# A change to a kernel

A Trainium2 kernel in raw Bass. Each change is traced through the code before it is run; then its result is given, and at the end why.

## The inputs

From the reference program:

~~~python
D_MODEL = 1024
BATCH = 1
SEQ = 1024
DEPTH = 1
N_MEM = 256
HEAD_DIM = 64
BLOCK = 128
WINDOW = 128
WIN_HEADS = 4
WIN_KV_HEADS = 2
DIFF_HEADS = 4
DIFF_QK_DIM = 64
DIFF_V_DIM = 2 * DIFF_QK_DIM
RWKV_HEADS = 4
RWKV_HEAD = 64
W_LORA = 64
A_LORA = 64
G_LORA = 128
X_HEADS = 4
X_HEAD_DIM = 128
D_FF = -(-8 * D_MODEL // (3 * 256)) * 256
RMS_EPS = 1e-6
GN_EPS = 64e-5
WIN_WIDTH = WIN_HEADS * HEAD_DIM
DIFF_WIDTH = DIFF_HEADS * DIFF_V_DIM
RWKV_WIDTH = RWKV_HEADS * RWKV_HEAD
MIX_WIDTH = WIN_WIDTH + DIFF_WIDTH + RWKV_WIDTH
RWKV_IN = 3 * RWKV_WIDTH + W_LORA + A_LORA + G_LORA
IN_SIZES = (WIN_WIDTH, WIN_KV_HEADS * HEAD_DIM, WIN_KV_HEADS * HEAD_DIM,
            2 * DIFF_HEADS * DIFF_QK_DIM, 2 * DIFF_HEADS * DIFF_QK_DIM, DIFF_WIDTH, RWKV_IN)
IN_WIDTH = sum(IN_SIZES)
RWKV_SIZES = (RWKV_WIDTH, RWKV_WIDTH, RWKV_WIDTH, W_LORA, A_LORA, G_LORA)
kernel_name = 'hybrid_parallel_heads_bidir_encoder'
f32 = jnp.float32
~~~

The reference program's inputs, by name, type and shape:

~~~text
x: float32 [1, 1024, 1024]
mem: float32 [1, 256, 1024]
norm_mix: float32 [1, 1024]
w_in: float32 [1, 1024, 3072]
win_sink: float32 [1, 4]
diff_lq1: float32 [1, 64]
diff_lk1: float32 [1, 64]
diff_lq2: float32 [1, 64]
diff_lk2: float32 [1, 64]
diff_subln: float32 [1, 128]
rwkv_conv: float32 [1, 3, 1024]
rwkv_w0: float32 [1, 2, 256]
rwkv_w_up: float32 [1, 2, 64, 256]
rwkv_a0: float32 [1, 2, 256]
rwkv_a_up: float32 [1, 2, 64, 256]
rwkv_g_up: float32 [1, 128, 256]
rwkv_k_k: float32 [1, 256]
rwkv_k_a: float32 [1, 256]
rwkv_r_k: float32 [1, 4, 64]
rwkv_ln_g: float32 [1, 256]
rwkv_ln_b: float32 [1, 256]
w_out: float32 [1, 1024, 1024]
norm_cross: float32 [1, 1024]
norm_mem: float32 [1024]
x_wq: float32 [1, 1024, 512]
x_wkv: float32 [1, 1024, 1024]
x_wo: float32 [1, 512, 1024]
norm_ffn: float32 [1, 1024]
ffn_w_gu: float32 [1, 1024, 5632]
ffn_w_down: float32 [1, 2816, 1024]
norm_final: float32 [1024]
~~~

## The kernel

This version passes the check below. Parts that the changes do not touch are left out, as marked.

~~~python
import math
from contextlib import ExitStack
import concourse.bass as bass
from concourse import mybir
F32 = mybir.dt.float32
F32R = mybir.dt.float32r
ALU = mybir.AluOpType
ACT = mybir.ActivationFunctionType
AX_X = mybir.AxisListType.X
P = 128
D = 1024
T = 1024
NT = T // P
# ... lines 14 to 23 left out
C = 64
NCH = T // C
LEVELS = [2, 4, 8, 16, 32]
E05 = math.exp(-0.5)
LAM_INIT = 0.8 - 0.6 * math.exp(-0.3 * 0)
FF_ITERS = DFF // PW
C_ID = 0
C_ONES = 128
# ... lines 32 to 37 left out
def build(nc, io):
    out = io["out"]
    ctx = ExitStack()
    with ctx:
        base = 16512
        def at(name, kib, shape, dt=F32):
            return nc.alloc_sbuf_tensor_at(name, [P] + list(shape), dt, offset=base + int(kib * 1024))
        arena_end = 207.8
        ctx.enter_context(nc.sbuf_tensor("arena", [P, int(arena_end * 256)], F32))
        WH = at("WH", 0, [NW, PK, PW], F32R)
# ... lines 48 to 55 stand in the diff
        HL = at("HL", 76, [KD, T], F32R)
        MIX = at("MIX", 108, [8, T])
        BQ = at("BQ", 140, [4, T])
        BK = at("BK", 156, [4, T])
        BV = at("BV", 172, [NT, 512])
# ... lines 61 to 63 left out
        E_ = at("E_", 124, [4, T])
        TAB = at("TAB", 188, [1920])
        AT_ = at("AT_", 195.5, [T])
        OB = at("OB", 199.5, [2, NT, 128])
        KST = at("KST", 0, [2, 2, T], F32R)
        QST = at("QST", 16, [2, 2, 2, 2 * P], F32R)
        CIN = at("CIN", 140, [8, T + 2])
        QW = at("QW", 173, [4, T], F32R)
        KW = at("KW", 189, [2, 2, T], F32R)
        AV = at("AV", 132, [NT, 128])
# ... lines 74 to 89 stand in the diff
                self.bank = 4 * i
                self.G = at(n + "G", b, [2, 4, 2, P])
                self.PAD = at(n + "PAD", b + 8, [2, 2, 2, P])
                self.QQ = at(n + "QQ", b + 12, [2, 4, P])
                self.RH = at(n + "RH", b + 16, [4, 2, C])
                self.LT = at(n + "LT", b + 18, [4, P])
                self.XX = at(n + "XX", b + 20, [4, P])
                self.WU = at(n + "WU", b + 22, [4, 2, C])
                self.BT = at(n + "BT", 132 + 2 * i, [4, C])
# ... lines 99 to 108 stand in the diff
        AL = at("AL", 124, [4, T], F32R)
        XN2 = at("XN2", 172, [2, D])
        QC = at("QC", 180, [4, T])
        KM = at("KM", 196, [4, MEM])
        VM = at("VM", 200, [2, 512])
# ... lines 114 to 122 left out
        PS = ctx.enter_context(nc.psum_tensor("PS", [P, 8, 512], F32))
        def sem(name):
            return ctx.enter_context(nc.semaphore(name))
        ID = CN[:, C_ID:C_ID + 128]
        ONES = CN[:, C_ONES:C_ONES + 128]
        I64 = CN[:, C_I64:C_I64 + 64]
# ... lines 129 to 134 stand in the diff
        CO = SM[:, 80:96]
        HS, HR = SM[:, 96:104], SM[:, 104:112]
        WM, WSUM, WSNK, WR = (SM[:, c:c + 6] for c in (332, 338, 344, 350))
        CM, CL, CR = (SM[:, c:c + 8] for c in (356, 364, 372))
        MS, MR = SM[:, 268:270], SM[:, 270:272]
        FS, FR = SM[:, 272:280], SM[:, 280:288]
# ... lines 141 to 144 left out
        PTC_CONV, PTC_W0, PTC_A0, PTC_KK, PTC_KA, PTC_RK, PTC_LNG, PTC_LNB = 0, 24, 28, 32, 34, 36, 38, 40
        def col(i):
            return PT[:, i:i + 1]
        raw_full = [sem(f"raw_full{i}") for i in range(NRAW)]
        w_hi, w_lo, w_used = sem("w_hi"), sem("w_lo"), sem("w_used")
        consts_in, vecs_in, tab_in = sem("consts_in"), sem("vecs_in"), sem("tab_in")
# ... lines 151 to 155 left out
        def slab(w, c0, rows=D):
# ... lines 157 to 182 left out
        job_evac = sem("job_evac")
        NJ = len(proj_cols)
# ... lines 185 to 188 left out
        for kind, _ in jobs2:
# ... lines 190 to 194 left out
        for kind, _ in jobs2:
# ... lines 196 to 203 left out
        sq_done, hs_done, hstd, hn_done, ht_done, hm_evac = (sem(k) for k in ("sq_done", "hs_done", "hstd", "hn_done", "ht_done", "hm_evac"))
        lam_s, lam_e = sem("lam_s"), sem("lam_e")
        k_staged, q_staged = sem("k_staged"), sem("q_staged")
        wb_in, qw_lo, w_qk, w_nm, w_exp, w_p, w_tr, w_pt, w_pv, w_mix = (
            sem(k) for k in ("wb_in", "qw_lo", "w_qk", "w_nm", "w_exp", "w_p", "w_tr", "w_pt", "w_pv", "w_mix"))
        NWU = 2 * NT
# ... lines 210 to 213 left out
        pads, r_conv, r_vt, r_vte, r_sq, r_kn, r_std, r_act, r_kk = (
            sem(k) for k in ("pads", "r_conv", "r_vt", "r_vte", "r_sq", "r_kn", "r_std", "r_act", "r_kk"))
        r_z, r_sig, r_c, r_exp, r_pre, r_scm, r_eh = (sem(k) for k in ("r_z", "r_sig", "r_c", "r_exp", "r_pre", "r_scm", "r_eh"))
        g_pe, g_act, g_dve, g_pool = ([sem(f"{k}{i}") for i in range(2)] for k in ("g_pe", "g_act", "g_dve", "g_pool"))
        pad_zero, masks_in = sem("pad_zero"), sem("masks_in")
        pad_done = [sem("pad_done0"), sem("pad_done1")]
        c_mm, c_z, y_mm, y_add = sem("c_mm"), sem("c_z"), sem("y_mm"), sem("y_add")
        p_rk, p_mm, p_cen, p_sq, p_std, p_bon, p_y = (sem(k) for k in ("p_rk", "p_mm", "p_cen", "p_sq", "p_std", "p_bon", "p_y"))
# ... lines 222 to 226 left out
        NPR = NT // 2
        LV = len(LEVELS)
        G_PE, G_ACT, G_DVE, G_POOL = 8 + 2 * LV + 2, 3 + LV + 1, 5 + LV + 1, 1 + LV
# ... lines 230 to 235 left out
        def _(sp):
            def load(p):
                w, r0, c0 = pieces[p]
                if p >= NRAW:
                    sp.wait_ge(w_hi, p - NRAW + 1)
                    sp.wait_ge(w_lo, p - NRAW + 1)
                sp.dma_start(RAW[:, p % NRAW], w[r0:r0 + PK * P, c0:c0 + PW].rearrange("(k p) c -> p k c", p=P)
                             ).then_inc(raw_full[p % NRAW], 16)
            sp.dma_start(XT[:, 0], io["x"][0, 0:P, :]).then_inc(n1.full[0], 16)
            sp.dma_start(GB[:, :], io["norm_mix"][0:1, :].broadcast_to([P, D])).then_inc(gain_in["mix"], 16)
            sp.dma_start(CN[:, :], io["consts"]).then_inc(consts_in, 16)
            sp.dma_start(XT[:, 1], io["x"][0, P:2 * P, :]).then_inc(n1.full[1], 16)
            for p in range(NRAW):
                load(p)
            for tt in range(2, NT):
                sp.wait_ge(n1.xn, tt - 1)
                sp.dma_start(XT[:, tt % 2], io["x"][0, tt * P:(tt + 1) * P, :]).then_inc(n1.full[tt % 2], 16)
            for p in range(NRAW, 4 * NJ):
# ... lines 254 to 260 stand in the diff
            sp.wait_ge(mix_hi, 8)
            sp.dma_start(GBM[:, :], io["norm_mem"].rearrange("(a d) -> a d", a=1).broadcast_to([P, D])).then_inc(gain_in["mem"], 16)
            for tt in range(2):
                sp.dma_start(MX[:, tt], io["mem"][0, tt * P:(tt + 1) * P, :]).then_inc(nm.full[tt], 16)
            sp.dma_start(GBC[:, :], io["norm_cross"][0:1, :].broadcast_to([P, D])).then_inc(gain_in["cross"], 16)
            for p in range(4 * NJ + NRAW, N_LIN + NRAW):
                load(p)
            sp.wait_ge(c_lo, NT)
            sp.dma_start(GBF[:, :], io["norm_ffn"][0:1, :].broadcast_to([P, D])).then_inc(gain_in["ffn"], 16)
            sp.dma_start(GBL[:, :], io["norm_final"].rearrange("(a d) -> a d", a=1).broadcast_to([P, D])).then_inc(gain_in["final"], 16)
            for p in range(N_LIN + NRAW, len(pieces)):
                load(p)
            for tt in range(NT):
                sp.wait_ge(l_o, tt + 1)
                sp.dma_start(out[0, tt * P:(tt + 1) * P, :], FO[:, tt % 2]).then_inc(out_done[tt % 2], 16)
            for s in out_done:
                sp.wait_ge(s, 8 * NT)
        @block.gpsimd
        def _(pool):
            chain = [0]
            def link(ins):
                chain[0] += 1
                ins.then_inc(pool_chain, 1)
                pool.wait_ge(pool_chain, chain[0])
            pool.dma_start(VROWS[0:24, :], io["rwkv_conv"][0].rearrange("j (c p) -> (j c) p", p=P)).then_inc(vecs_in, 16)
            pool.dma_start(VROWS[24:28, :], io["rwkv_w0"][0].rearrange("d (c p) -> (d c) p", p=P)).then_inc(vecs_in, 16)
            pool.dma_start(VROWS[28:32, :], io["rwkv_a0"][0].rearrange("d (c p) -> (d c) p", p=P)).then_inc(vecs_in, 16)
            pool.dma_start(VROWS[32:34, :], io["rwkv_k_k"].rearrange("l (c p) -> (l c) p", p=P)).then_inc(vecs_in, 16)
            pool.dma_start(VROWS[34:36, :], io["rwkv_k_a"].rearrange("l (c p) -> (l c) p", p=P)).then_inc(vecs_in, 16)
# ... lines 290 to 297 stand in the diff
            for i, k in enumerate(("diff_lq1", "diff_lk1", "diff_lq2", "diff_lk2")):
                pool.dma_start(LQ[i], io[k].broadcast_to([P, 64])).then_inc(vecs_in, 16)
            def lo(p):
                pool.wait_ge(w_hi, p + 1)
                pool.tensor_tensor(WL[:, p % NW], RAW[:, p % NRAW], WH[:, p % NW].bitcast(F32), ALU.subtract).then_inc(w_lo, 1)
            for p in range(24):
                lo(p)
            pool.dma_start(TAB[:, :], io["dist"]).then_inc(tab_in, 16)
            pool.wait_ge(w_used, 24)
            pool.wait_ge(w_lo, 24)
            pool.wait_ge(job_evac, 24)
# ... lines 309 to 311 left out
            for h in range(4):
                if h >= 2:
                    pool.wait_ge(qk_done, 16 * (h - 1))
                for c in range(2):
                    same, other = slice(64 * c, 64 * c + 64), slice(64 - 64 * c, 128 - 64 * c)
                    ins = stage(KST[same, h % 2, c, :], KST[other, h % 2, c, :], BK[same, h, :])
                ins.then_inc(k_staged, 1)
                for g in range(4):
# ... lines 320 to 322 left out
                    for c in range(2):
                        same, other = slice(64 * c, 64 * c + 64), slice(64 - 64 * c, 128 - 64 * c)
                        src = BQ[same, h, 2 * P * g:2 * P * (g + 1)]
                        link(stage(QST[same, n % 2, 0, c, :], QST[same, n % 2, 1, c, :], src))
# ... lines 327 to 349 stand in the diff
                ins.then_inc(pad_zero, 1)
                lvl = C_LT[d]
                for m in range(NPR):
                    n = NPR * d + m
                    for i, sl in enumerate(slots):
                        pool.wait_ge(g_pe[i], G_PE * n)
                        pool.wait_ge(g_dve[i], G_DVE * n + 2)
# ... lines 357 to 359 left out
                        pool.tensor_tensor(qt, qt, ID.unsqueeze(1).broadcast_to([P, 4, P]), ALU.subtract).then_inc(g_pool[i], 1)
                        pool.tensor_tensor(sl.LT[:, :, :].rearrange("p u (c k) -> p u c k", c=2), sl.G[:, 0, :, 0, :].rearrange("p u (c k) -> p u c k", c=2),
                                           CN[:, lvl + 64:lvl + 128].unsqueeze(1).unsqueeze(1).broadcast_to([P, 4, 2, C]), ALU.mult).then_inc(g_pool[i], 1)
                    for l in range(1, LV):
                        for i, sl in enumerate(slots):
                            pool.wait_ge(g_pe[i], G_PE * n + 9 + 2 * (l - 1))
                            m0 = lvl + 64 * (l + 1)
                            pool.tensor_tensor(sl.LT[:, :, :].rearrange("p u (c k) -> p u c k", c=2), sl.G[:, 0, :, 0, :].rearrange("p u (c k) -> p u c k", c=2),
                                               CN[:, m0:m0 + 64].unsqueeze(1).unsqueeze(1).broadcast_to([P, 4, 2, C]), ALU.mult).then_inc(g_pool[i], 1)
# ... lines 369 to 373 left out
        def _(act):
            chain = [0]
            done_hi = [0]
            def link(ins):
                chain[0] += 1
                ins.then_inc(act_chain, 1)
                act.wait_ge(act_chain, chain[0])
# ... lines 381 to 407 left out
            def evac_proj(j):
# ... lines 409 to 411 left out
                for i in range(4):
                    ct, half = i // 2, i % 2
                    t0 = half * 512
# ... lines 415 to 426 left out
                    elif c0 == AQ0:
                        for hp in range(2):
                            rows = slice(64 * hp, 64 * hp + 64)
                            a = act.activation(QW[rows, 2 * ct + hp, t0:t0 + 512], bank[i][rows], ACT.Copy, scale=0.125)
                        a.then_inc(job_evac, 1)
                    elif i < 2:
                        t0 = i * 512
# ... lines 434 to 460 left out
            def d_evac(h):
                for b in range(2):
                    act.wait_ge(ht_done, 2 * h + b + 1)
                    act.activation(MIX[:, h, b * 512:b * 512 + 512], PS[:, 7, :], ACT.Copy).then_inc(hm_evac, 1)
            d_exp(0)
            d_exp(1)
            for u in range(32):
                h, qb = u // 8, u % 8
                for b in range(2):
# ... lines 470 to 472 left out
                    act.activation(AT_[:, b * 512:b * 512 + 512], PS[:, 4 + b, :], ACT.Copy).then_inc(at_evac, 1)
# ... lines 474 to 478 left out
                act.activation(OB[:, h % 2, qb, :], PS[:, 6, 0:128], ACT.Copy, scale=CO[:, 4 * (u % 2):4 * (u % 2) + 1]).then_inc(o_evac, 1)
# ... lines 480 to 485 left out
            d_square(3)
            d_std(3)
            d_evac(3)
            act.wait_ge(qk_done, 64)
# ... lines 490 to 495 stand in the diff
                for g in range(2):
                    c = 2 * (u % 3) + g
                    act.activation(WP_[:, u % 3, g, 0:nk * P], WP_[:, u % 3, g, 0:nk * P], ACT.Exp, bias=WM[:, c:c + 1], accum_out=WSUM[:, c:c + 1])
                snk = WSNK[:, 2 * (u % 3):2 * (u % 3) + 2]
                act.activation(snk, snk, ACT.Exp).then_inc(w_exp, 1)
            def w_out_evac(u):
                qb, kv, _, _ = window(u)
                act.wait_ge(w_pv, u + 1)
                act.activation(MIX[:, 4 + kv, qb * P:(qb + 1) * P], PS[:, 6 + u % 2, 0:P], ACT.Copy).then_inc(w_mix, 1)
            w_exps(0)
            w_exps(1)
            for u in range(NWU):
                _, _, _, nk = window(u)
# ... lines 509 to 513 left out
                a = act.activation(WT_[:, u % 2, 0:4, :], PS[:, 4, :].rearrange("p (k q) -> p k q", k=4), ACT.Copy)
                if nk == 3:
                    a = act.activation(WT_[:, u % 2, 4:6, :], PS[:, 5, 0:256].rearrange("p (k q) -> p k q", k=2), ACT.Copy)
                a.then_inc(w_pt, 1)
# ... lines 518 to 550 stand in the diff
                        rows = slice(64 * hp, 64 * hp + 64)
                        for kr in range(2):
                            a = act.activation(sl.PAD[rows, :, hp, kr, :].rearrange("p a (c k) -> p a c k", c=2), KR[rows, kr, :, 2 * t:2 * t + 2, :], ACT.Copy)
                    a.then_inc(pad_done[i], 1)
# ... lines 555 to 558 left out
                for m in range(NPR):
                    n = NPR * d + m
                    pe0 = G_PE * n
                    for i, sl in enumerate(slots):
                        act.wait_ge(g_pe[i], pe0 + 1)
                        act.activation(sl.RH[:, :, 0, :], PS[:, sl.bank + 3, 0:256].rearrange("p (u k) -> p u k", k=C), ACT.Copy)
                        act.activation(sl.BT[:, :, :], PS[:, sl.bank + 3, 256:512].rearrange("p (u k) -> p u k", k=C), ACT.Copy).then_inc(g_act[i], 1)
                    for i, sl in enumerate(slots):
                        act.wait_ge(g_pe[i], pe0 + 7)
                        act.activation(sl.KT[:, :, :], PS[:, sl.bank + 1, 0:256].rearrange("p (u k) -> p u k", k=C), ACT.Copy).then_inc(g_act[i], 1)
                        act.wait_ge(g_pe[i], pe0 + 8)
                        act.activation(sl.RH[:, :, 1, :], PS[:, sl.bank + 2, 0:256].rearrange("p (u k) -> p u k", k=C), ACT.Copy).then_inc(g_act[i], 1)
                    for l in range(LV):
                        for i, sl in enumerate(slots):
                            act.wait_ge(g_pe[i], pe0 + 9 + 2 * l)
                            act.activation(sl.XX[:, :, :].rearrange("p u k -> p (u k)"), PS[:, sl.bank + 3, :], ACT.Copy).then_inc(g_act[i], 1)
# ... lines 575 to 595 left out
            def evac2(j):
                kind, i = jobs2[j]
# ... lines 598 to 617 left out
            def c_exps(qb):
# ... lines 619 to 621 left out
                for h in range(4):
                    c = 4 * (qb % 2) + h
                    a = act.activation(CP[:, qb % 2, h * 256:h * 256 + 256], PS[:, 6 * (qb % 2) + h // 2, 256 * (h % 2):256 * (h % 2) + 256], ACT.Exp,
                                       bias=CM[:, c:c + 1], scale=sc, accum_out=CL[:, c:c + 1])
# ... lines 626 to 672 left out
        def _(dve):
            chain = [0]
            def link(ins):
                chain[0] += 1
                ins.then_inc(dve_chain, 1)
                dve.wait_ge(dve_chain, chain[0])
            TT, TS, STT = dve.tensor_tensor, dve.tensor_scalar, dve.scalar_tensor_tensor
            def norm(nn, src, dst, S, R, gb, gain, hdst, ldst):
                def scale(tt):
# ... lines 682 to 707 left out
            def d_max(u):
# ... lines 709 to 711 left out
                for i, c in enumerate((1, 0)):
# ... lines 713 to 718 left out
                    t0 = 896 - P * qb
                    ins = dve.tensor_tensor_reduce(E_[:, n % 4, :].rearrange("p (b c) -> p b c", c=512), PS[:, 2 * c:2 * c + 2, :],
# ... lines 721 to 725 left out
            def d_sums(h):
                dve.wait_ge(sq_done, h + 1)
                dve.tensor_reduce(HS, BQ[:, h, :].rearrange("p (t c) -> p t c", t=NT), AX_X, ALU.add).then_inc(hs_done, 1)
            def d_scale(h):
# ... lines 730 to 734 left out
                TT(BQ[:, h, :].rearrange("p (t c) -> p t c", t=NT), o, SUB.unsqueeze(1).broadcast_to([P, NT, 128]), ALU.mult).then_inc(hn_done, 1)
            d_max(0)
            d_max(1)
            for u in range(32):
# ... lines 739 to 745 left out
                STT(E_[:, e0, :], E_[:, e1, :], CO[:, k + 2:k + 3], E_[:, e0, :], ALU.mult, ALU.add).then_inc(comb_done, 1)
                if u + 2 < 32:
                    d_max(u + 2)
                if u % 8 == 1 and u > 8:
                    d_sums(u // 8 - 1)
                if u % 8 == 3 and u > 8:
# ... lines 752 to 764 stand in the diff
                    for hp in range(2):
# ... lines 766 to 772 stand in the diff
                dve.wait_ge(w_qk, u + 1)
                if u >= 3:
                    dve.wait_ge(w_tr, u - 2)
                for g in range(2):
                    ins = dve.tensor_tensor_reduce(WP_[:, u % 3, g, 0:n], PS[:, 2 * (u % 2) + g, 0:n], WB_[:, 2 * kv + g, off:off + n], 1.0, -3.0e38,
                                                   ALU.add, ALU.max, m[:, g:g + 1])
# ... lines 779 to 782 left out
                TS(m, m, -1.0, None, ALU.mult).then_inc(w_nm, 1)
            def w_norm(u):
                _, _, _, nk = window(u)
                c = slice(2 * (u % 3), 2 * (u % 3) + 2)
                dve.wait_ge(w_exp, u + 1)
                link(TT(WR[:, c], WSUM[:, c], WSNK[:, c], ALU.add))
# ... lines 789 to 848 stand in the diff
                    dve.wait_ge(masks_in, 16)
                order = list(range(NCH)) if d == 0 else list(range(NCH - 1, -1, -1))
                def chain_step(j):
                    dve.wait_ge(c_mm, (NCH - 2) * d + j)
                    for ct in range(2):
                        ins = STT(KR[:, 0, ct, order[j + 1], :], PS[:, 2, 64 * ct:64 * ct + 64], DD[:, 16 * ct + order[j]:16 * ct + order[j] + 1],
                                  BKt[:, 1, ct, order[j], :], ALU.mult, ALU.add)
                    ins.then_inc(c_z, 1)
                def chain_start(m):
                    for i in range(2):
                        dve.wait_ge(g_dve[i], G_DVE * (NPR * d + m + 1))
                    if m == 0:
                        dve.memset(KR[:, 0, :, order[0], :], 0.0)
                        dve.tensor_copy(KR[:, 0, :, order[1], :], BKt[:, 1, :, order[0], :]).then_inc(c_z, 1)
                def add_y(m):
                    dve.wait_ge(y_mm, NPR * d + m + 1)
                    y = YY[:, :, C * first_chunk(d, m):C * (first_chunk(d, m) + 4)]
                    TT(y, PS[:, 6, :].rearrange("p (a t) -> p a t", a=2), y, ALU.add).then_inc(y_add, 1)
                for m in range(NPR):
                    n = NPR * d + m
                    pe0 = G_PE * n
                    for i, sl in enumerate(slots):
                        for k in range(4):
                            dve.wait_ge(g_pe[i], pe0 + 2 + k)
                            kind, ct = k // 2, k % 2
# ... lines 874 to 898 left out
                    for i, sl in enumerate(slots):
                        t = tile_of(d, m, i)
                        dve.wait_ge(g_pe[i], pe0 + G_PE)
# ... lines 902 to 910 left out
                        if d == 0:
                            dve.tensor_copy(y, h).then_inc(g_dve[i], 1)
                        else:
                            TT(y, h, y, ALU.add).then_inc(g_dve[i], 1)
# ... lines 915 to 918 left out
            dve.wait_ge(y_add, 2 * NPR)
            for ct in range(2):
                ins = STT(CV[:, ct, :], CV[:, ct, :], col(PTC_RK + ct), KS[:, ct, :], ALU.mult, ALU.mult)
            ins.then_inc(p_rk, 1)
            def flat(t):
                return t.rearrange("p a (b c) -> p (a b) c", c=512)
# ... lines 925 to 931 stand in the diff
            link(TT(YY[:, :, :], YY[:, :, :], S2_[:, :, :], ALU.mult))
            for ct in range(2):
                ins = TS(YY[:, ct, :], YY[:, ct, :], col(PTC_LNG + ct), col(PTC_LNB + ct), ALU.mult, ALU.add)
            link(ins)
            dve.wait_ge(p_bon, 1)
            link(TT(YY[:, :, :], YY[:, :, :], S3_[:, :, :], ALU.add))
            dve.wait_ge(p_mm, 4)
            TT(flat(MIX[:, 6:8, :]), PS[:, 4:8, :], flat(YY[:, :, :]), ALU.mult).then_inc(p_y, 1)
            for k in range(8):
                src = (4, 5, 0, 1, 2, 3, 6, 7)[k]
                dve.wait_ge(mix_hi, k + 1)
                TT(HL[:, k, :], MIX[:, src, :], HH[:, k, :].bitcast(F32), ALU.subtract).then_inc(mix_lo, 1)
# ... lines 944 to 947 left out
            def add_x(j, i):
                dve.wait_ge(w_used, end2[j])
                for k in range(4):
                    xs = X[:, 2 * k:2 * k + 2, i * PW:(i + 1) * PW]
                    ins = TT(xs, PS[:, 4 * (j % 2) + k, :].rearrange("p (t c) -> p t c", t=2), xs, ALU.add)
                ins.then_inc(job2_dve, 1)
            dve.wait_ge(x_in, 16 * NT)
# ... lines 955 to 1011 left out
        def _(pe):
# ... lines 1013 to 1108 left out
            for u in range(32):
# ... lines 1110 to 1123 left out
                for kt in range(NT):
                    mm = pe.matmul(PS[:, 6, 0:P], AT_[:, kt * P:(kt + 1) * P], BV[:, kt, h * P:(h + 1) * P], start=(kt == 0), stop=(kt == NT - 1))
                mm.then_inc(pv_done, 1)
                if qb == 4 and h:
                    d_head(h - 1)
            d_head(3)
            pe.wait_ge(hm_evac, 8)
# ... lines 1131 to 1137 stand in the diff
                    pe.wait_ge(w_nm, u - 1)
                for g in range(2):
                    for part in range(2):
                        mm = pe.matmul(PS[:, 2 * (u % 2) + g, 0:nk * P], QW[:, 2 * kv + g, qb * P:(qb + 1) * P], KW[:, kv, part, first * P:(first + nk) * P],
                                       start=part == 0, stop=part == 1, skip_group_check=True)
                mm.then_inc(w_qk, 1)
            def w_values(u):
                qb, kv, first, nk = window(u)
                pe.wait_ge(w_pt, u + 1)
                if u >= 2:
                    pe.wait_ge(w_mix, u - 1)
# ... lines 1149 to 1155 left out
            for u in range(NWU):
                _, _, _, nk = window(u)
# ... lines 1158 to 1162 left out
                for g in range(2):
                    for k in range(nk):
                        i = nk * g + k
                        mm = pe.transpose(PS[:, 4 + i // 4, P * (i % 4):P * (i % 4) + P], WP_[:, u % 3, g, k * P:(k + 1) * P], ID)
                mm.then_inc(w_tr, 1)
                if u:
# ... lines 1169 to 1197 stand in the diff
                def chain_step(j):
                    pe.wait_ge(c_z, (NCH - 1) * d + j)
                    for ct in range(2):
                        for hp in range(2):
                            r = slice(64 * hp, 64 * hp + 64)
                            mm = mm1(PS[r, 2, 64 * ct:64 * ct + 64], BKt[r, 0, ct, order[j], :], KR[r, 0, ct, order[j], :])
# ... lines 1204 to 1212 left out
                for m in range(NPR):
# ... lines 1214 to 1217 left out
                    for i, sl in enumerate(slots):
                        t, b0 = tile_of(d, m, i), sl.bank
                        pe.wait_ge(g_act[i], ac0)
                        pe.wait_ge(g_dve[i], dv0)
# ... lines 1222 to 1226 left out
                        for k in range(4):
                            if k == 3:
                                pe.wait_ge(g_act[i], ac0 + 1)
                            kind, ct = k // 2, k % 2
# ... lines 1231 to 1267 left out
                    for i, sl in enumerate(slots):
                        pe.wait_ge(g_dve[i], dv0 + 5 + LV)
                        if m:
                            pe.wait_ge(*((c_z, (NCH - 1) * d + 4 * m) if i == 0 else (y_add, n)))
                        for u in range(4):
                            mm = mm1(PS[:, sl.bank + 2, P * u:P * u + P], sl.QQ[:, 1, u, :], sl.RH[:, u, :, :].rearrange("p b k -> p (b k)"))
                        mm.then_inc(g_pe[i], 1)
                    for i, sl in enumerate(slots):
                        t, b0 = tile_of(d, m, i), sl.bank
                        pe.wait_ge(g_act[i], ac0 + 4 + LV)
# ... lines 1278 to 1285 left out
                        for ct in range(2):
                            for step in range(3):
                                for hp in range(2):
# ... lines 1289 to 1291 left out
                                    elif step == 1:
                                        mm1(PS[o, b0 + 1, 256 + P * ct:256 + P * ct + P], VT[:, t, 64 * u:64 * u + 64], sl.G[:, 1, u, 1, :], stop=False)
                                    else:
                                        mm = mm1(PS[o, b0 + 1, 256 + P * ct:256 + P * ct + P], sl.WU[:, u, 1, :], sl.G[:, 0, u, 1, :], start=False)
                        mm.then_inc(g_pe[i], 1)
# ... lines 1297 to 1304 stand in the diff
            def head_sums(bank, src):
                for ct in range(2):
                    for half in range(2):
                        mm = pe.matmul(PS[:, bank + 2 * ct + half, :], ONES, src[:, ct, 512 * half:512 * half + 512], start=True, stop=True)
                mm.then_inc(p_mm, 1)
# ... lines 1310 to 1314 left out
            pe.wait_ge(p_bon, 1)
# ... lines 1316 to 1430 left out
def kernel(**inputs):
# ... lines 1432 to 1437 left out
    io = {k[3:]: nc.dram_tensor(k, v.shape, mybir.dt.from_np(v.dtype), kind="ExternalInput").ap() for k, v in arrays.items()}
    io["out"] = nc.dram_tensor("out_x", (1, T, D), F32, kind="ExternalOutput").ap()
# ... lines 1440 to 1442 left out
~~~

## The check

Each version is built for the chip and then run in the instruction-level simulator with its race detector on. The run must end, and the outputs must be finite and agree with the reference within bounds. A version can fail by a data race, a semaphore race, a deadlock, NaN or inf, wrong values, a read of memory that it has not written, or a refusal by the build. The simulator fills memory that was never written with NaN and refuses most reads of bytes that still belong to an earlier tile. The race detector takes semaphore waits and drains, with what follows from them, as order. Queue order serves between TensorE's matmuls and transposes, except in the row-tile case below; on another engine it does not order a compute instruction's write after an earlier compute instruction's read, whatever the distance. It also counts as data races, when nothing orders them, two engines on one PSUM bank and 32-partition quadrant, reads included; two matmuls from different row tiles of one tiling mode into one bank and quadrant; and two Pool instructions in which different Q7 cores both read or both write the same 16 partitions, the cores being counted from each operand's start partition. A wait on an engine's compute instruction covers its earlier compute instructions. Most reads of SBUF or PSUM bytes last written under another tensor's name are refused, padding included.

## Change 1, to the kernel above

~~~diff
--- before.py
+++ after.py
@@ -48,8 +48,8 @@
         WL = at("WL", 12, [NW, PK, PW], F32R)
         RAW = at("RAW", 24, [NRAW, PK, PW])
         CN = at("CN", 30, [C_LEN])
-        WA = at("WA", 35.25, [2, 256])
-        GU = at("GU", 37.25, [256])
+        WA = at("WA", 35.25, [2, 2, 256])
+        GU = at("GU", 39.25, [256])
         BC = at("BC", 38.25, [1024])
         SM = at("SM", 42.25, [432])
         HH = at("HH", 44, [KD, T], F32R)
@@ -74,16 +74,17 @@
         WP_ = at("WP_", 44, [3, 2, 384])
         WT_ = at("WT_", 53, [2, 6, 128])
         WB_ = at("WB_", 59, [4, 384])
-        CV = at("CV", 44, [8, T])
+        CV = CIN[:, :, 2:T + 2]
+        TMP = at("TMP", 136, [T])
         KK = at("KK", 76, [2, T])
         YY = at("YY", 84, [2, T])
         VT = at("VT", 92, [NT, 2 * P])
         KS = at("KS", 100, [2, T])
-        KR = at("KR", 140, [2, 2, NCH, C])
-        BKt = at("BKt", 156, [2, 2, NCH, C])
-        S1_ = at("S1_", 172, [2, T])
-        S2_ = at("S2_", 180, [2, T])
-        S3_ = at("S3_", 188, [2, T])
+        KR = at("KR", 44, [2, 2, NCH, C])
+        BKt = at("BKt", 60, [2, 2, NCH, C])
+        S1_ = at("S1_", 0, [2, T])
+        S2_ = at("S2_", 8, [2, T])
+        S3_ = at("S3_", 16, [2, T])
         class Slot:
             def __init__(self, i):
                 b, n = 172 * i, f"s{i}_"
@@ -99,10 +100,8 @@
                 self.KT = at(n + "KT", 133 + 2 * i, [4, C])
         slots = [Slot(0), Slot(1)]
         MK = at("MK", 204, [2, MK_LEN])
-        EH = at("EH", 202, [32])
-        DD = at("DD", 202.25, [32])
-        HT = at("HT", 202.5, [32])
-        SCM = at("SCM", 196, [T])
+        KDN = at("KDN", 172, [2, T])
+        SCM = at("SCM", 136, [T])
         FO = at("FO", 180, [2, D])
         X = at("X", 140, [NT, D])
         AH = at("AH", 108, [4, T], F32R)
@@ -129,6 +128,7 @@
         SUB, SINK = BC[:, 512:640], BC[:, 640:644]
         LQ = [BC[:, 648 + 64 * i:712 + 64 * i] for i in range(4)]
         SS, RS = SM[:, 0:8], SM[:, 8:16]
+        EH, DD, HT = (SM[:, c:c + 32] for c in (112, 144, 176))
         LAM = SM[:, 16:20]
         MM, NM, LL = SM[:, 20:24], SM[:, 24:28], SM[:, 28:32]
         PT = SM[:, 32:74]
@@ -254,7 +254,7 @@
                 load(p)
             for p in range(4 * NJ, 4 * NJ + NRAW):
                 load(p)
-            sp.wait_ge(y_add, 8)
+            sp.wait_ge(p_y, 1)
             for tt in range(NT):
                 sp.dma_start(X[:, tt], io["x"][0, tt * P:(tt + 1) * P, :]).then_inc(x_in, 16)
             sp.wait_ge(mix_lo, 8)
@@ -290,8 +290,9 @@
             pool.dma_start(VROWS[36:38, :], io["rwkv_r_k"][0].rearrange("(c h) p -> c (h p)", h=2)).then_inc(vecs_in, 16)
             pool.dma_start(VROWS[38:40, :], io["rwkv_ln_g"].rearrange("l (c p) -> (l c) p", p=P)).then_inc(vecs_in, 16)
             pool.dma_start(VROWS[40:42, :], io["rwkv_ln_b"].rearrange("l (c p) -> (l c) p", p=P)).then_inc(vecs_in, 16)
-            pool.dma_start(WA[0:64], io["rwkv_w_up"][0].rearrange("d l c -> l d c")).then_inc(vecs_in, 16)
-            pool.dma_start(WA[64:128], io["rwkv_a_up"][0].rearrange("d l c -> l d c")).then_inc(vecs_in, 16)
+            link(pool.memset(WA[:, :, :, :], 0.0))
+            pool.dma_start(WA[0:64, :, 0], io["rwkv_w_up"][0].rearrange("d l c -> l d c")).then_inc(vecs_in, 16)
+            pool.dma_start(WA[64:128, :, 1], io["rwkv_a_up"][0].rearrange("d l c -> l d c")).then_inc(vecs_in, 16)
             pool.dma_start(GU[:, :], io["rwkv_g_up"][0]).then_inc(vecs_in, 16)
             pool.dma_start(SUB, io["diff_subln"].broadcast_to([P, 128])).then_inc(vecs_in, 16)
             pool.dma_start(SINK, io["win_sink"].broadcast_to([P, 4])).then_inc(vecs_in, 16)
@@ -327,23 +328,22 @@
                         for part in range(2):
                             ins = pool.tensor_copy(QST[other, n % 2, part, c, :], QST[same, n % 2, part, c, :].bitcast(F32))
                     ins.then_inc(q_staged, 1)
-            for p in range(24, 4 * NJ):
+            for p in range(24, 28):
+                lo(p)
+            pool.wait_ge(hm_evac, 8)
+            pool.memset(CIN[:, :, 0:1], 0.0)
+            pool.memset(CIN[:, :, T + 1:T + 2], 0.0).then_inc(pads, 1)
+            for p in range(28, 4 * NJ):
                 lo(p)
             pool.wait_ge(w_used, 4 * NJ)
             pool.dma_start(WB_[:, :, :], io["win_bias"].rearrange("p (h k) -> p h k", h=4)).then_inc(wb_in, 16)
-            pool.memset(CIN[:, :, 0:1], 0.0)
-            pool.memset(CIN[:, :, T + 1:T + 2], 0.0).then_inc(pads, 1)
+            pool.wait_ge(r_conv, 8)
+            link(pool.memset(SCM[:, :], 1.0))
+            pool.memset(SCM[:, 0:T:C], 0.0).then_inc(r_scm, 1)
             for d in range(2):
                 if d == 0:
                     pool.wait_ge(w_mix, NWU)
                     pool.dma_start(MK[:, :, :], io["masks"].rearrange("p (d k) -> p d k", d=2)).then_inc(masks_in, 16)
-                else:
-                    for i in range(2):
-                        pool.wait_ge(g_act[i], G_ACT * NPR)
-                        pool.wait_ge(g_pe[i], G_PE * NPR)
-                        pool.wait_ge(g_dve[i], G_DVE * NPR)
-                link(pool.memset(SCM[:, :], 1.0))
-                pool.memset(SCM[:, 0:T:C], 0.0).then_inc(r_scm, 1)
                 pool.wait_ge(r_pre, d + 1)
                 for sl in slots:
                     ins = pool.memset(sl.PAD[:, :, :, :, :], 0.0)
@@ -490,6 +490,25 @@
             for j in range(6, NJ):
                 hi(min(4 * j + 10, 4 * NJ))
                 evac_proj(j)
+                if j == NJ - 2:
+                    act.wait_ge(r_conv, 7)
+                    act.activation(CV[0:64, 6, :], CV[0:64, 6, :], ACT.Tanh).then_inc(r_act, 1)
+                    act.wait_ge(r_conv, 8)
+                    act.activation(CV[:, 7, :], CV[:, 7, :], ACT.Sigmoid).then_inc(r_act, 1)
+            def r_sigmoids(d):
+                for kind, dst, vec in ((0, S1_, PTC_W0), (1, S3_, PTC_A0)):
+                    for ct in range(2):
+                        act.wait_ge(r_z, 4 * d + 2 * kind + ct + 1)
+                        act.activation(dst[:, ct, :].rearrange("p (b c) -> p b c", c=512), PS[:, 3 * ct:3 * ct + 2, :], ACT.Sigmoid,
+                                       bias=col(vec + 2 * d + ct)).then_inc(r_sig, 1)
+            act.wait_ge(r_sq, 1)
+            act.activation(S2_[:, :, :], KK[:, :, :], ACT.Square).then_inc(r_act, 1)
+            r_sigmoids(0)
+            for b in range(4):
+                act.wait_ge(r_vt, b + 1)
+                act.activation(VT[:, 2 * b:2 * b + 2, :], PS[:, b, :].rearrange("p (t c) -> p t c", t=2), ACT.Copy).then_inc(r_vte, 1)
+            act.wait_ge(r_kn, 1)
+            act.activation(S2_[:, :, :].rearrange("p a (b c) -> p (a b) c", c=512), PS[:, 4:8, :], ACT.Sqrt).then_inc(r_std, 1)
             def w_exps(u):
                 _, _, _, nk = window(u)
                 act.wait_ge(w_nm, u + 1)
@@ -518,33 +537,21 @@
                 if u:
                     w_out_evac(u - 1)
             w_out_evac(NWU - 1)
-            act.wait_ge(r_conv, 1)
-            for b in range(4):
-                act.wait_ge(r_vt, b + 1)
-                act.activation(VT[:, 2 * b:2 * b + 2, :], PS[:, b, :].rearrange("p (t c) -> p t c", t=2), ACT.Copy).then_inc(r_vte, 1)
-            act.wait_ge(r_sq, 1)
-            act.activation(S1_[:, :, :], KK[:, :, :], ACT.Square).then_inc(r_act, 1)
-            act.activation(CV[0:64, 6, :], CV[0:64, 6, :], ACT.Tanh).then_inc(r_act, 1)
-            act.activation(CV[:, 7, :], CV[:, 7, :], ACT.Sigmoid).then_inc(r_act, 1)
-            act.wait_ge(r_kn, 1)
-            act.activation(S2_[:, :, :].rearrange("p a (b c) -> p (a b) c", c=512), PS[:, 4:8, :], ACT.Sqrt).then_inc(r_std, 1)
             for d in range(2):
-                act.wait_ge(r_z, d + 1)
-                if d == 0:
-                    act.wait_ge(r_kk, 1)
-                for ct in range(2):
-                    act.activation(S1_[:, ct, :].rearrange("p (b c) -> p b c", c=512), PS[:, 2 * ct:2 * ct + 2, :], ACT.Sigmoid, bias=col(PTC_W0 + 2 * d + ct))
-                for ct in range(2):
-                    a = act.activation(S3_[:, ct, :].rearrange("p (b c) -> p b c", c=512), PS[:, 4 + 2 * ct:6 + 2 * ct, :], ACT.Sigmoid, bias=col(PTC_A0 + 2 * d + ct))
-                a.then_inc(r_sig, 1)
+                if d:
+                    for i in range(2):
+                        act.wait_ge(g_pe[i], G_PE * NPR)
+                        act.wait_ge(g_dve[i], G_DVE * NPR)
+                    r_sigmoids(1)
+                    act.wait_ge(y_add, NPR)
                 act.wait_ge(r_c, d + 1)
                 c1, cx = ((S2_, 1.0), (S1_, 1.0)) if d == 0 else ((S1_, -1.0), (S2_, -1.0))
                 def v4(t):
                     return t[:, :, :].rearrange("p a (c k) -> p (a c) k", k=C)
-                act.activation(KR[:, 1].rearrange("p a c k -> p (a c) k"), v4(c1[0]), ACT.Exp, scale=c1[1])
-                act.activation(BKt[:, 0].rearrange("p a c k -> p (a c) k"), v4(c1[0]), ACT.Exp, scale=-c1[1])
-                act.activation(KR[:, 0].rearrange("p a c k -> p (a c) k"), v4(cx[0]), ACT.Exp, scale=cx[1])
-                act.activation(EH[:, :], HT[:, :], ACT.Exp).then_inc(r_exp, 1)
+                act.activation(BKt[:, 0].rearrange("p a c k -> p (a c) k"), v4(c1[0]), ACT.Exp, scale=-c1[1]).then_inc(r_exp, 1)
+                act.activation(KR[:, 1].rearrange("p a c k -> p (a c) k"), v4(c1[0]), ACT.Exp, scale=c1[1]).then_inc(r_exp, 1)
+                act.activation(KR[:, 0].rearrange("p a c k -> p (a c) k"), v4(cx[0]), ACT.Exp, scale=cx[1]).then_inc(r_exp, 1)
+                act.activation(EH, HT, ACT.Exp).then_inc(r_exp, 1)
                 def pad(i, m):
                     sl, t = slots[i], tile_of(d, m, i)
                     for hp in range(2):
@@ -752,13 +759,21 @@
                     d_scale(u // 8 - 1)
             d_sums(3)
             d_scale(3)
+            dve.wait_ge(pads, 1)
+            for c in range(8):
+                dve.wait_ge(job_evac, 4 * (6 + c // 2 + 1))
+                link(TS(TMP[:, :], CIN[:, c, 0:T], col(PTC_CONV + c), None, ALU.mult))
+                link(STT(TMP[:, :], CIN[:, c, 1:T + 1], col(PTC_CONV + 8 + c), TMP[:, :], ALU.mult, ALU.add))
+                STT(CV[:, c, :], CV[:, c, :], col(PTC_CONV + 16 + c), TMP[:, :], ALU.mult, ALU.add).then_inc(r_conv, 1)
+                dve.wait_ge(r_conv, c + 1)
             dve.wait_ge(job_evac, 4 * (NJ - 1))
             for ct in range(2):
                 for half in range(2):
                     for hp in range(2):
                         rows, other, t = slice(64 * hp, 64 * hp + 64), slice(64 - 64 * hp, 128 - 64 * hp), slice(512 * half, 512 * half + 512)
-                        STT(QW[other, 2 * ct + hp, t], PS[rows, 4 * ((NJ - 2) % 2) + 2 * ct + half, :], 0.125, QW[rows, 2 * ct + hp, t].bitcast(F32),
+                        ins = STT(QW[other, 2 * ct + hp, t], PS[rows, 4 * ((NJ - 2) % 2) + 2 * ct + half, :], 0.125, QW[rows, 2 * ct + hp, t].bitcast(F32),
                             ALU.mult, ALU.subtract)
+            ins.then_inc(qw_lo, 1)
             dve.wait_ge(job_evac, 4 * (NJ - 1) + 2)
             for half in range(2):
                 for kv in range(2):
@@ -766,7 +781,48 @@
                         rows, t = slice(64 * kv, 64 * kv + 64), slice(512 * half, 512 * half + 512)
                         ins = TT(KW[64 * hp:64 * hp + 64, kv, 1, t], PS[rows, 4 * ((NJ - 1) % 2) + half, :], KW[rows, kv, 0, t].bitcast(F32), ALU.subtract)
             ins.then_inc(qw_lo, 1)
+            dve.wait_ge(job_evac, 4 * NJ)
+            for ct in range(2):
+                ins = TS(KK[:, ct, :], CV[:, 2 + ct, :], col(PTC_KK + ct), None, ALU.mult)
+            ins.then_inc(r_sq, 1)
             dve.wait_ge(wb_in, 16)
+            def ch(t):
+                return t.rearrange("p (c k) -> p c k", k=C)
+            def r_kk_steps():
+                dve.wait_ge(r_std, 1)
+                for ct in range(2):
+                    link(TS(S2_[:, ct, :], S2_[:, ct, :], 1e-12, None, ALU.max))
+                    link(dve.reciprocal(S2_[:, ct, :], S2_[:, ct, :]))
+                    yield
+                    link(TT(KK[:, ct, :], KK[:, ct, :], S2_[:, ct, :], ALU.mult))
+                    yield
+            def r_decay_steps(d):
+                if d == 0:
+                    dve.wait_ge(r_scm, 1)
+                for ct in range(2):
+                    dve.wait_ge(r_sig, 4 * d + ct + 1)
+                    link(TS(S1_[:, ct, :], S1_[:, ct, :], -E05, None, ALU.mult))
+                    link(dve.tensor_tensor_scan(S2_[:, ct, :], SCM[:, :], S1_[:, ct, :], 0.0, ALU.mult, ALU.add))
+                    yield
+                    h = HT[:, 16 * ct:16 * ct + 16]
+                    link(TS(h, S2_[:, ct, C - 1:T:C], 0.5, None, ALU.mult))
+                    link(TT(ch(S2_[:, ct, :]), ch(S2_[:, ct, :]), h.unsqueeze(2).broadcast_to([P, NCH, C]), ALU.subtract))
+                    yield
+                    ins = TT(S1_[:, ct, :], S2_[:, ct, :], S1_[:, ct, :], ALU.subtract)
+                    if ct == 0:
+                        yield
+                ins.then_inc(r_c, 1)
+                yield
+                kd = KDN if d else KS
+                for ct in range(2):
+                    dve.wait_ge(r_sig, 4 * d + 3 + ct)
+                    link(TS(kd[:, ct, :], S3_[:, ct, :], -1.0, col(PTC_KA + ct), ALU.add, ALU.mult))
+                    link(STT(kd[:, ct, :], kd[:, ct, :], 1.0, CV[:, 2 + ct, :], ALU.add, ALU.mult))
+                    yield
+                    link(TT(S3_[:, ct, :], S3_[:, ct, :], KK[:, ct, :], ALU.mult))
+                    yield
+                if d:
+                    link(TT(KS[:, :, :], KS[:, :, :], KDN[:, :, :], ALU.add))
             def w_max(u):
                 _, kv, first, nk = window(u)
                 off, n, m = (first - (u // 2 - 1)) * P, nk * P, WM[:, 2 * (u % 3):2 * (u % 3) + 2]
@@ -789,60 +845,43 @@
                 link(dve.reciprocal(WR[:, c], WR[:, c]))
                 pr = WP_[:, u % 3, :, 0:nk * P]
                 TT(pr, pr, WR[:, c].unsqueeze(2).broadcast_to([P, 2, nk * P]), ALU.mult).then_inc(w_p, 1)
+            steps = [r_kk_steps(), r_decay_steps(0)]
+            def prepare():
+                while steps:
+                    try:
+                        return next(steps[0])
+                    except StopIteration:
+                        steps.pop(0)
             w_max(0)
             w_max(1)
             w_norm(0)
             for u in range(NWU):
+                prepare()
                 if u + 2 < NWU:
                     w_max(u + 2)
                 if u + 1 < NWU:
                     w_norm(u + 1)
-            dve.wait_ge(w_mix, NWU)
-            dve.wait_ge(pads, 1)
-            dve.wait_ge(job_evac, 4 * NJ)
-            for c in (4, 5, 2, 3, 6, 7, 0, 1):
-                link(TS(CV[:, c, :], CIN[:, c, 0:T], col(PTC_CONV + c), None, ALU.mult))
-                link(STT(CV[:, c, :], CIN[:, c, 1:T + 1], col(PTC_CONV + 8 + c), CV[:, c, :], ALU.mult, ALU.add))
-                ins = STT(CV[:, c, :], CIN[:, c, 2:T + 2], col(PTC_CONV + 16 + c), CV[:, c, :], ALU.mult, ALU.add)
-            ins.then_inc(r_conv, 1)
-            dve.wait_ge(r_conv, 1)
-            for ct in range(2):
-                ins = TS(KK[:, ct, :], CV[:, 2 + ct, :], col(PTC_KK + ct), None, ALU.mult)
-            ins.then_inc(r_sq, 1)
-            dve.wait_ge(r_std, 1)
-            link(TS(S2_[:, :, :], S2_[:, :, :], 1e-12, None, ALU.max))
-            link(dve.reciprocal(S2_[:, :, :], S2_[:, :, :]))
-            TT(KK[:, :, :], KK[:, :, :], S2_[:, :, :], ALU.mult).then_inc(r_kk, 1)
-            def ch(t):
-                return t[:, :, :].rearrange("p a (c k) -> p (a c) k", k=C)
+            while steps:
+                prepare()
             def slot(t, i):
-                return t[:, i].rearrange("p a c k -> p (a c) k")
+                return t[:, i]
+            def by_chunk(t):
+                return t.rearrange("p a (c k) -> p a c k", k=C)
             for d in range(2):
-                dve.wait_ge(r_sig, d + 1)
-                link(TS(S1_[:, :, :], S1_[:, :, :], -E05, None, ALU.mult))
-                dve.wait_ge(r_scm, d + 1)
-                for ct in range(2):
-                    ins = dve.tensor_tensor_scan(S2_[:, ct, :], SCM[:, :], S1_[:, ct, :], 0.0, ALU.mult, ALU.add)
-                link(ins)
-                link(TS(HT[:, :], S2_[:, :, C - 1:T:C].rearrange("p a c -> p (a c)"), 0.5, None, ALU.mult))
-                link(TT(ch(S2_), ch(S2_), HT[:, :].unsqueeze(2).broadcast_to([P, 32, C]), ALU.subtract))
-                TT(S1_[:, :, :], S2_[:, :, :], S1_[:, :, :], ALU.subtract).then_inc(r_c, 1)
-                dve.wait_ge(r_exp, d + 1)
-                for ct in range(2):
-                    ins = TS(S2_[:, ct, :], S3_[:, ct, :], -1.0, col(PTC_KA + ct), ALU.add, ALU.mult)
-                link(ins)
-                link(STT(S2_[:, :, :], S2_[:, :, :], 1.0, CV[:, 2:4, :], ALU.add, ALU.mult))
-                if d == 0:
-                    dve.tensor_copy(KS[:, :, :], S2_[:, :, :])
-                else:
-                    TT(KS[:, :, :], KS[:, :, :], S2_[:, :, :], ALU.add)
-                TT(slot(BKt, 1), ch(S2_), slot(BKt, 0), ALU.mult)
-                link(TT(S3_[:, :, :], S3_[:, :, :], KK[:, :, :], ALU.mult))
-                TT(slot(BKt, 0), ch(S3_), slot(BKt, 0), ALU.mult)
-                TT(slot(KR, 1), slot(KR, 1), CV[:, 0:2, :].rearrange("p a (c k) -> p (a c) k", k=C), ALU.mult)
-                TT(slot(KR, 0), slot(KR, 0), ch(KK), ALU.mult)
-                link(dve.memset(DD[:, :], 0.0))
-                e2, d2 = EH[:, :].rearrange("p (a c) -> p a c", a=2), DD[:, :].rearrange("p (a c) -> p a c", a=2)
+                if d:
+                    for _ in r_decay_steps(1):
+                        pass
+                kd = KDN if d else KS
+                dve.wait_ge(r_exp, 4 * d + 1)
+                TT(slot(BKt, 1), by_chunk(kd[:, :, :]), slot(BKt, 0), ALU.mult)
+                link(TT(slot(BKt, 0), by_chunk(S3_[:, :, :]), slot(BKt, 0), ALU.mult))
+                dve.wait_ge(r_exp, 4 * d + 2)
+                TT(slot(KR, 1), slot(KR, 1), by_chunk(CV[:, 0:2, :]), ALU.mult)
+                dve.wait_ge(r_exp, 4 * d + 3)
+                TT(slot(KR, 0), slot(KR, 0), by_chunk(KK[:, :, :]), ALU.mult)
+                dve.wait_ge(r_exp, 4 * d + 4)
+                link(dve.memset(DD, 0.0))
+                e2, d2 = EH.rearrange("p (a c) -> p a c", a=2), DD.rearrange("p (a c) -> p a c", a=2)
                 dst = d2[:, :, 0:15] if d == 0 else d2[:, :, 1:16]
                 TT(dst, e2[:, :, 0:15], e2[:, :, 1:16], ALU.mult).then_inc(r_pre, 1)
                 if d == 0:
@@ -925,7 +964,9 @@
             dve.wait_ge(p_mm, 1)
             STT(flat(YY[:, :, :]), PS[:, 0:4, :], -1.0 / C, flat(YY[:, :, :]), ALU.mult, ALU.add).then_inc(p_cen, 1)
             dve.wait_ge(p_mm, 2)
-            TT(flat(S3_[:, :, :]), PS[:, 4:8, :], flat(CV[:, 4:6, :]), ALU.mult).then_inc(p_bon, 1)
+            for ct in range(2):
+                ins = TT(S3_[:, ct, :].rearrange("p (b c) -> p b c", c=512), PS[:, 4 + 2 * ct:6 + 2 * ct, :], CV[:, 4 + ct, :].rearrange("p (b c) -> p b c", c=512), ALU.mult)
+            ins.then_inc(p_bon, 1)
             dve.wait_ge(p_std, 1)
             link(dve.reciprocal(S2_[:, :, :], S2_[:, :, :]))
             dve.wait_ge(p_cen, 1)
@@ -1131,7 +1172,30 @@
             for j in range(6, NJ):
                 proj(j)
             pe.wait_ge(job_evac, 4 * NJ)
-            pe.wait_ge(qw_lo, 1)
+            def r_inputs(d, k):
+                kind, ct = k // 2, k % 2
+                for half in range(2):
+                    mm = pe.matmul(PS[:, 3 * ct + half, :], WA[:, d, kind, P * ct:P * ct + P], CV[:, 6, 512 * half:512 * half + 512], start=True, stop=True)
+                mm.then_inc(r_z, 1)
+            pe.wait_ge(qw_lo, 2)
+            pe.wait_ge(job_evac, 4 * NJ)
+            pe.wait_ge(r_act, 2)
+            for k in range(4):
+                if k >= 2:
+                    pe.wait_ge(r_sig, k - 1)
+                r_inputs(0, k)
+            pe.wait_ge(r_sig, 4)
+            for tt in range(NT):
+                for ct in range(2):
+                    mm = pe.transpose(PS[:, tt // 2, 256 * (tt % 2) + P * ct:256 * (tt % 2) + P * ct + P], CV[:, 4 + ct, tt * P:(tt + 1) * P], ID)
+                if tt % 2:
+                    mm.then_inc(r_vt, 1)
+            pe.wait_ge(r_act, 3)
+            for ct in range(2):
+                for half in range(2):
+                    mm = pe.matmul(PS[:, 4 + 2 * ct + half, :], ONES, S2_[:, ct, 512 * half:512 * half + 512], start=True, stop=True)
+            mm.then_inc(r_kn, 1)
+            pe.wait_ge(r_vte, 4)
             def w_scores(u):
                 qb, kv, first, nk = window(u)
                 if u >= 2:
@@ -1169,29 +1233,9 @@
                     w_values(u - 1)
             w_values(NWU - 1)
             pe.wait_ge(w_mix, NWU)
-            pe.wait_ge(r_conv, 1)
-            for tt in range(NT):
-                for ct in range(2):
-                    mm = pe.transpose(PS[:, tt // 2, 256 * (tt % 2) + P * ct:256 * (tt % 2) + P * ct + P], CV[:, 4 + ct, tt * P:(tt + 1) * P], ID)
-                if tt % 2:
-                    mm.then_inc(r_vt, 1)
-            pe.wait_ge(r_act, 1)
-            for ct in range(2):
-                for half in range(2):
-                    mm = pe.matmul(PS[:, 4 + 2 * ct + half, :], ONES, S1_[:, ct, 512 * half:512 * half + 512], start=True, stop=True)
-            mm.then_inc(r_kn, 1)
-            pe.wait_ge(r_act, 3)
-            pe.wait_ge(r_vte, 4)
-            pe.wait_ge(r_kk, 1)
             for d in range(2):
-                for ct in range(2):
-                    for half in range(2):
-                        t0 = 512 * half
-                        pe.matmul(PS[:, 2 * ct + half, :], WA[0:64, d, P * ct:P * ct + P], CV[0:64, 6, t0:t0 + 512], start=True, stop=True)
-                        mm = pe.matmul(PS[:, 4 + 2 * ct + half, :], WA[64:128, d, P * ct:P * ct + P], CV[64:128, 6, t0:t0 + 512], start=True, stop=True)
-                mm.then_inc(r_z, 1)
                 pe.wait_ge(r_pre, d + 1)
-                pe.wait_ge(r_exp, d + 1)
+                pe.wait_ge(r_exp, 4 * d + 3)
                 order = list(range(NCH)) if d == 0 else list(range(NCH - 1, -1, -1))
                 def mm1(dst, lhsT, rhs, start=True, stop=True):
                     return pe.matmul(dst, lhsT, rhs, start=start, stop=stop, skip_group_check=True)
@@ -1297,8 +1341,15 @@
                 for i in range(2):
                     pe.wait_ge(g_act[i], G_ACT * NPR * (d + 1))
                     pe.wait_ge(g_dve[i], G_DVE * NPR * (d + 1))
-                for j in range(4 * (NPR - 1), NCH - 1):
+                for k, j in enumerate(range(4 * (NPR - 1), NCH - 1)):
+                    if d == 0:
+                        if k >= 2:
+                            pe.wait_ge(r_sig, 4 + k - 1)
+                        r_inputs(1, k)
                     chain_step(j)
+                if d == 0:
+                    pe.wait_ge(r_sig, 4 + 2)
+                    r_inputs(1, 3)
                 pe.wait_ge(c_z, (NCH - 1) * (d + 1))
                 state_out(NPR - 1)
                 pe.wait_ge(y_add, NPR * (d + 1))
~~~

### Trace

1. The hunks in order.
- WA grows to `[2, 2, 256]` at 35.25; GU moves to 39.25.
- CV becomes the view `CIN[:, :, 2:T + 2]`; TMP at 136; KR, BKt to 44 and 60; S1_, S2_, S3_ to 0, 8, 16.
- KDN at 172, SCM at 136; EH, DD, HT move into SM.
- SP waits `p_y` before loading X.
- Pool zeroes WA, moves the pads, builds SCM once.
- ACT takes tanh and sigmoid at `j == NJ - 2`, then square, sigmoids, VT copies and sqrt before the windows; `r_exp` and `r_sig` count finer.
- DVE convolves in place, adds a `qw_lo` increment, and interleaves generators with the windows.
- The bonus product is split per ct.
- PE gets `r_inputs` on banks 0, 1, 3, 4, before the windows and in the chain tail.

2. Do WA and GU fit? WA takes 2\*2\*256\*4 = 4 KiB, 35.25 to 39.25; GU takes 1 KiB, to 40.25. BC begins at 38.25, so both lie over BC columns 0 to 511. The printed users start at `SUB, SINK = BC[:, 512:640]`, and 512 columns are exactly 2 KiB, ending at 40.25. No printed line touches BC below 512. This closes on the printed lines.

3. Do the WA halves have writers? `link(pool.memset(WA[:, :, :, :], 0.0))` waits its own completion before the DMAs to `[0:64, :, 0]` and `[64:128, :, 1]`. Kind 0 then multiplies the a-LoRA rows of CV[6] by zero, and kind 1 the tanh rows. Full-row matmuls give the old products.

4. Is the convolution safe in place? For c = 0 it waits `job_evac` 28, for c = 2 it waits 32, for c = 7 it waits 40. Each tap is linked, and the last STT reads and writes the same addresses, one element to one element. TMP is reused only after `dve.wait_ge(r_conv, c + 1)`. The pads come from Pool after `hm_evac` 8, when BQ, BK and BV beneath CIN are finished with. ACT waits `r_conv` 7 and 8 before tanh and sigmoid. It closes.

5. Could the Pool wait on `hm_evac` deadlock? Pool does low pieces 24 to 27 first, which serve job 6. The heads complete without pieces past those, ACT's `d_evac(3)` precedes its job loop, and PE waits `hm_evac` 8 before job 6. ACT's earlier `hi` calls are left out; no printed line shows a cycle.

6. Are the PSUM banks ordered before the windows? PE waits `qw_lo` 2 and `job_evac` 4\*NJ. Trips k = 0, 1 fill banks 0–1 and 3–4; k = 2 waits `r_sig` 1, k = 3 waits `r_sig` 2; the VT transposes wait `r_sig` 4. Key norms go to banks 4–7 after `r_act` 3. Scores on banks 0–3 wait `r_vte` 4. Banks 4–5 get window transposes only after `w_p`, which follows ACT's window exponentials, queued behind ACT's sqrt. No bank has two engines at once, which the Trainium skill's PSUM page would make a collision.

7. Does ACT write KR and BKt over live WP_, WT_, WB_? Those exponentials stand after `w_out_evac(NWU - 1)`, whose `w_pv` follows every score, `w_max` and transpose. The bytes 44 to 76 are free by then.

8. Is direction 1 ordered? `r_sigmoids(1)` waits `g_pe` and `g_dve` for both slots before writing S1_ and S3_ over slot 0. In the chain tail, k = 0, 1 are free to go, k = 2 waits `r_sig` 5, the last waits `r_sig` 6; the targets are banks 0, 1, 3, 4 and the chain uses bank 2. KR is rewritten only after `y_add` NPR. Pool's PAD memset waits `r_pre` 2, which follows all four `r_exp` of that direction and so the reads of S2_. It closes on these lines; `state_out` is left out.

9. CV now has to live as long as the old array at 44 did. Which bytes does it own? CIN is 8 rows of 1026 floats: 8\*1026\*4 = 32832 bytes, 32 KiB plus 64. From 140 KiB it ends at 172 KiB + 64 bytes. Row 7 starts at element 7182; element 8192, the first at 172 KiB, is row 7 index 1010, which is CV[:, 7, 1008]. So CV[:, 7, 1008:1024] lies in 172.0 to 172.0625 KiB.

10. Who else has those 64 bytes? `b, n = 172 * i` gives slot 1 base 172, and `self.G = at(n + "G", b, [2, 4, 2, P])` puts s1_G[0, 0, 0, 0:16] there. KDN at 172 puts KDN[:, 0, 0:16] there too. G[:, 0, :, 0, :] is read by Pool for LT on every pair and is a whole product matrix, so it is written on every trip, m = 0 to 3, in both directions. KDN[:, ct, :] is wholly written by `r_decay_steps(1)`. In the old layout CIN was dead by then and CV ended at 76, so the overlap was harmless.

11. Is CV[:, 7] read after that? ACT puts the sigmoid gate in it before the windows. The only printed companion is GU, whose product is multiplied at the end: `dve.wait_ge(p_mm, 4)`, then `PS[:, 4:8, :]` times YY into MIX. The gate matmul itself is in left-out lines. Its place can be bounded: banks 4–7 hold the bonus sums until `p_bon`, and PE has `pe.wait_ge(p_bon, 1)` just before the remaining lines. Before that the slots use those banks throughout. So the gate product into banks 4–7 comes after the scans, and no hunk saves CV[:, 7] elsewhere.

12. What happens at that read? Tokens 1008 to 1023 of the gate lie in bytes last written as s1_G, in direction 1, long after the sigmoid. The read goes under CIN's name. Semaphores order the slot writes before it, so there is no race; the check refuses most reads of bytes last written under another tensor's name. Were it allowed, the last 16 tokens would get wrong gates.

13. Do other CV rows share this? Row 6 ends at element 7181, below 172 KiB, so rows 0 to 5, read for r, k, v and bonus, are intact. The X load over 140 to 172 waits `p_y` 1, after all CV reads.

14. Weighed: ordering, counts and PSUM banks close on the printed lines. The one fault is the 64-byte tail of the in-place CV beneath slot 1's G, met on every schedule at the gate matmul. The forecast is a refused read of another tensor's data.

Verdict before the run: it reads memory that it has not written, or goes out of bounds (chance of passing: 6 in 100).

### Result

The version read memory that it had not written, or went out of bounds.

~~~text
RuntimeError: Attempt to read data for sbuf tensor CIN_72 (id: 30) accessed memory that's potentially conflicting with
  - s1_G_98 (line 44, 
~~~

## Trying a fix

Steps 9 to 12 found this fault: the message's CIN_72 is the tensor under CV, and s1_G_98 is slot 1's G over its last 64 bytes. The message is cut after that name. A repair must start slot 1 and KDN at 172.0625.

~~~diff
--- before.py
+++ after.py
@@ -88,5 +88,5 @@
         class Slot:
             def __init__(self, i):
-                b, n = 172 * i, f"s{i}_"
+                b, n = 172.0625 * i, f"s{i}_"
                 self.bank = 4 * i
                 self.G = at(n + "G", b, [2, 4, 2, P])
@@ -101,5 +101,5 @@
         slots = [Slot(0), Slot(1)]
         MK = at("MK", 204, [2, MK_LEN])
-        KDN = at("KDN", 172, [2, T])
+        KDN = at("KDN", 172.0625, [2, T])
         SCM = at("SCM", 136, [T])
         FO = at("FO", 180, [2, D])
~~~

CIN ends at 172.0625 KiB, where slot 1 and KDN now begin, so the gate row stays whole. Slot 1 ends at 196.0625; the 64 new bytes belonged to the old SCM, and KW there is finished after the windows. KDN still lies exactly over G, so their order is unchanged. KM comes later. The remaining risk is a second fault in left-out lines, chiefly the closing reads of S1_, S2_ and S3_ beneath WH and WL. Chance of passing: 80 in 100.

The patched version passed the check.

The patch cures the fault: no other tensor named in the printed lines now has the 64-byte tail while the gate row is live, with no wait added and every hunk kept. It was not run on a chip, and KDN's move was not tested alone. "must start slot 1 and KDN at 172.0625" is too strong: a somewhat higher base, or another place for CIN, could also serve. "KM comes later" guessed at left-out lines; the pass does not contradict it.

## Why change 1 failed

The deciding rule is the check's: most reads of bytes last written under another tensor's name are refused. Before the change CV was a tensor of its own at 44, and CIN was dead once the convolution ended, so its tail could lie under slot 1.

That the reader is the gate product is likely; its lines are left out. If so, a chip would take G values for gate values there, which means wrong values for 16 tokens; this was not run.

The trace in hindsight. Steps 9 and 10 decided it: the tail of CIN and slot 1's base.

Step 2 is loosely worded, and false if it is read of each tensor alone, though its conclusion about BC holds: "to 40.25. BC begins at 38.25, so both lie over BC columns 0 to 511". WA ends at 39.25 and so covers columns 0 to 255; GU covers 256 to 511. Only together do they cover 0 to 511.

Step 11 rested on left-out lines for the gate matmul's place, bounded by `pe.wait_ge(p_bon, 1)`; the result bears out a CIN read after s1_G was written, but does not name the reader. Step 5 left the earlier `hi` calls open, and the forecast of the try left open the closing reads of S1_, S2_ and S3_. The patched version, which keeps the other hunks, passes, which settles these and the BC question of step 2 for the simulator.

To carry over. When a scratch buffer becomes the long-lived home of a result, add up its full size in bytes, padding columns included, and compare its whole byte range with that of each tensor written during the longer life.
